# A change to a kernel

A Trainium2 kernel in Tile. Each change is traced through the code before it is run; then its result is given, and at the end why.

## The inputs

From the reference program:

~~~python
D_MODEL = 1024
BATCH = 1
SEQ = 512
DEPTH = 1
CHUNK = 64
ROPE_THETA = 10000.0
RMS_EPS = 1e-6
NEG_INF = -1e30
A_HEADS = 8
A_HEAD_DIM = 64
A_WIDTH = A_HEADS * A_HEAD_DIM
IDX_HEADS = 8
IDX_DIM = 64
IDX_ROPE_DIM = 32
TOPK_MAX = 256
SPARSE_Q_BLOCK = 32
B_HEADS = 8
B_NOPE_DIM = 64
B_ROPE_DIM = 32
B_QK_DIM = B_NOPE_DIM + B_ROPE_DIM
B_V_DIM = 64
B_WIDTH = B_HEADS * B_V_DIM
Q_LORA = 384
KV_LORA = 256
DENSE_Q_BLOCK = 128
D_MIX = A_WIDTH + B_WIDTH
IN_SPLITS = (A_WIDTH, A_WIDTH, A_WIDTH, A_WIDTH, IDX_HEADS * IDX_DIM, IDX_DIM, IDX_HEADS,
             Q_LORA, KV_LORA, B_ROPE_DIM, B_WIDTH)
D_IN = 4 * A_WIDTH + IDX_HEADS * IDX_DIM + IDX_DIM + IDX_HEADS + Q_LORA + KV_LORA + B_ROPE_DIM + B_WIDTH
kernel_name = "hybrid_dsa_mla_parallel_heads"
_drawn_inputs = setup_inputs
def setup_inputs(seed: int = 0) -> dict:
    key = jax.random.key(seed)
    ks = jax.random.split(key, 12)
    f32 = jnp.float32
    def gain(k, n):
        return 1.0 + 0.02 * jax.random.normal(k, (DEPTH, n), f32)
    x = jax.random.normal(ks[0], (BATCH, SEQ, D_MODEL), f32)
    norm_gain = gain(ks[1], D_MODEL)
    w_in = jax.random.normal(ks[2], (DEPTH, D_MODEL, D_IN), f32) * D_MODEL ** -0.5
    a_q_norm = gain(ks[3], A_HEAD_DIM)
    a_k_norm = gain(ks[4], A_HEAD_DIM)
    b_q_latent_norm = gain(ks[5], Q_LORA)
    b_kv_latent_norm = gain(ks[6], KV_LORA)
    w_uq = jax.random.normal(ks[7], (DEPTH, Q_LORA, B_HEADS * B_QK_DIM), f32) * Q_LORA ** -0.5
    w_ukv = jax.random.normal(ks[8], (DEPTH, KV_LORA, B_HEADS * (B_NOPE_DIM + B_V_DIM)), f32) * KV_LORA ** -0.5
    b_q_norm = gain(ks[9], B_QK_DIM)
    b_k_norm = gain(ks[10], B_QK_DIM)
    w_out = jax.random.normal(ks[11], (DEPTH, D_MIX, D_MODEL), f32) * D_MIX ** -0.5
    return {"x": x, "norm_gain": norm_gain, "w_in": w_in, "a_q_norm": a_q_norm,
            "a_k_norm": a_k_norm, "b_q_latent_norm": b_q_latent_norm,
            "b_kv_latent_norm": b_kv_latent_norm, "w_uq": w_uq, "w_ukv": w_ukv,
            "b_q_norm": b_q_norm, "b_k_norm": b_k_norm, "w_out": w_out}
def setup_inputs(seed=0):
    import zlib
    import numpy as np
    out = dict(_drawn_inputs(seed))
    spreads = {}
    factors = {'norm_gain': 6.317,
     'a_q_norm': 8.0,
     'a_k_norm': 8.0,
     'b_q_latent_norm': 8.0,
     'b_kv_latent_norm': 8.0,
     'b_q_norm': 8.0,
     'b_k_norm': 8.0}
    for name, (base, spread) in spreads.items():
        noise = np.random.default_rng([zlib.crc32(name.encode()), seed]).standard_normal(out[name].shape)
        drawn = base * np.exp(spread * noise) if base else spread * noise
        out[name] = __import__('jax').numpy.asarray(drawn.astype(out[name].dtype))
    for name, factor in factors.items():
        out[name] = (out[name] * factor).astype(out[name].dtype)
    return out
~~~

## The kernel

This version passes the check below.

~~~python
from contextlib import ExitStack
import numpy as np
import concourse.bass as bass
import concourse.tile as tile
from concourse import mybir
from concourse._compat import with_exitstack
F32 = mybir.dt.float32
F32R = mybir.dt.float32r
AF = mybir.ActivationFunctionType
OP = mybir.AluOpType
AX = mybir.AxisListType
S = 512
D = 1024
NT = S // 128
EPS = 1e-6
NEG = -1e30
TOPK = 128
COL = {"q_a": 0, "k_a": 512, "v_a": 1024, "g_a": 1536, "q_i": 2048, "k_i": 2560,
       "c_q": 2632, "c_kv": 3016, "k_rope": 3272, "g_b": 3304}
def constants():
    pos = np.arange(S, dtype=np.float32)
    def table(d):
        half = d // 2
        freqs = np.power(10000.0, -np.arange(half) * 2.0 / d).astype(np.float32)
        ang = (pos[:, None] * freqs[None, :]).astype(np.float64)
        c, s = np.cos(ang), np.sin(ang)
        t = np.stack([np.concatenate([c, c], 1), np.concatenate([-s, s], 1)], 1)
        return t.reshape(NT, 128, 2, d).transpose(1, 2, 0, 3).reshape(128, -1).astype(np.float32)
    q = np.arange(128)
    mask = np.where((q[None, :] // 64) <= (q[:, None] // 64), 0.0, NEG).astype(np.float32)
    wide = np.concatenate([np.zeros((128, 384), np.float32), mask], 1)
    return np.ascontiguousarray(
        np.concatenate([table(64), table(32), np.eye(128, dtype=np.float32), wide], 1))
AHEAD = 8
BANKS = {"mm": 3, "tr": 2, "sc": 2, "pv": 1}
LAG_KI = 7500
LAG_SMALL = 2500
LAG_QI = 3000
LAG_SCALE = 4200
LAG_QA = 6800
LAG_KA = 10500
KEEP_QI = 5
KEEP_GATE = 9
KEEP_QK = 9
KEEP_LATENT = 9
KEEP_EXP = 4
KEEP_UP = 4
WARM = 11
TK = (2, 5, 5, 13, 12, 6)
I0, I1, I2 = 9, 5, 20
B0, B1, B2, B3, B4 = 9, 84, 23, 11, 7
F0 = 6
A0, A1, OA = 2, 62, 18
W_A = (3, 2, 2)
STEPS_B = [("q", 0, 3), ("t", 1, 2), ("q", 0, 2), ("v", -2, 0), ("p", -1, 0), ("q", 0, 1), ("v", -2, 1),
           ("t", 1, 1), ("q", 0, 0), ("p", -1, 1), ("t", 1, 0), ("p", -1, 2)]
STEPS_A = [("q", 0, 3), ("q", 0, 2), ("v", -2, 0), ("v", -2, 1), ("q", 0, 1), ("p", -1, 1), ("p", -1, 0),
           ("q", 0, 0), ("p", -1, 2)]
DRAIN_B = [("p", 0, 2), ("v", -1, 0), ("p", 0, 0), ("v", -1, 1), ("p", 0, 1), ("v", 0, 0), ("v", 0, 1)]
DRAIN_A = [("v", -1, 0), ("p", 0, 0), ("v", -1, 1), ("p", 0, 1), ("v", 0, 0), ("p", 0, 2), ("v", 0, 1)]
TURN_BANK = ("pv", "tr", "tr")
PT_BANK_B = ("tr", "mm", "tr")
PT_BANK_A = ("mm", "tr", "tr")
Z_POOL_B, Z_POOL_A = (1, 3), (3, 0)
@with_exitstack
def layer(ctx: ExitStack, tc: tile.TileContext, x, norm_gain, w_in, a_q_norm, a_k_norm, b_q_latent,
          b_kv_latent, w_uq, w_ukv, b_q_norm, b_k_norm, w_out, cst, out):
    nc = tc.nc
    P = ctx.enter_context(tc.tile_pool(name="sb", bufs=1))
    PS = ctx.enter_context(tc.tile_pool(name="ps", bufs=1, space=bass.MemoryType.PSUM))
    ctx.enter_context(tc.manual_schedule(engines={mybir.EngineType.PE}))
    E = lambda e: nc.gpsimd if e == "P" else nc.vector
    BUFS = {"tmp": 5, "sml": 12, "b8": 4, "qk8": 4, "V": 2, "gm": 11, "bq": 2, "pt2": 4, "pt1": 4, "wst": 3, "wh": 9,
            "wl": 9, "z0": 2, "z1": 2, "z2": 2, "z3": 2, "m8": 4}
    def sb(tag, shape, dt=F32, name=None):
        return P.tile(list(shape), dt, name=name or tag, tag=tag, bufs=BUFS[tag])
    def tmp(shape=(128, 512)):
        return sb("tmp", shape)
    def small(n):
        return sb("sml", (128, n))
    def psum(tag):
        return PS.tile([128, 512], F32, name=tag, tag=tag, bufs=BANKS[tag])
    def f32(ap):
        return ap.bitcast(F32)
    def rows(ap, n):
        return bass.AP(tensor=ap.tensor, offset=ap.offset, ap=[[0, 128], [1, n]])
    def tok(t):
        return slice(t * 128, t * 128 + 128)
    clock = [0.0]
    waiting = []
    def matmul(o, l, r, start, stop):
        nc.tensor.matmul(o, l, r, start=start, stop=stop)
        clock[0] += max(r.shape[-1], 128) * 0.417
    def transpose(o, i, idn):
        nc.tensor.transpose(o, i, idn)
        clock[0] += 107.0
    def later(ns, fn, served=False):
        waiting.append((clock[0] + ns, len(waiting), fn, served))
    def serve(served=True):
        due = [w for w in waiting if w[0] <= clock[0] and w[3] == served]
        if due:
            w = min(due, key=lambda e: e[:2])
            waiting.remove(w)
            w[2]()
        return due
    def tick():
        while serve(False):
            pass
    def settle():
        while waiting:
            w = min(waiting, key=lambda e: e[:2])
            waiting.remove(w)
            w[2]()
    def run(g):
        for _ in g:
            tick()
    def take(g, n):
        for _ in range(n):
            if next(g, None) is None:
                return
            yield 1
    def weave(*streams):
        live = [[g, n, 0] for g, n in streams]
        while live:
            s = min(live, key=lambda e: e[2] / e[1])
            if next(s[0], None) is None:
                live.remove(s)
            s[2] += 1
            tick()
    def low(g, offset):
        while True:
            with tc.high_priority(offset=-offset):
                if next(g, None) is None:
                    return
            yield 1
    def mm3(o, lh, ll, rh, rl, first, last):
        matmul(o, lh, rh, first, False)
        matmul(o, lh, rl, False, False)
        matmul(o, ll, rh, False, last)
    def mm3w(o, lh, ll, rh, rl, first, last):
        matmul(o, lh, rh, first, False)
        matmul(o, ll, rh, False, False)
        matmul(o, lh, rl, False, last)
    def mm2(o, l, rh, rl, first, last):
        matmul(o, l, rh, first, False)
        matmul(o, l, rl, False, last)
    xv = x.rearrange("(t p) d -> p t d", p=128)
    xin = [sb("qk8", (128, 2, D), name=f"xin{i}") for i in range(2)]
    ident = P.tile([128, 128], F32, name="ident")
    grow = sb("z0", (128, 128), name="grow")
    wst = sb("qk8", (128, 8, 104), name="smw")
    wv = w_in.rearrange("(k p) c -> p k c", p=128)
    SWH, SWL = sb("V", (128, 8, 104), F32R, "swh"), sb("V", (128, 8, 104), F32R, "swl")
    for t in range(NT):
        nc.sync.dma_start(xin[t // 2][:, t % 2], xv[:, t])
    for a in range(0, 8, 4):
        ks = slice(a, a + 4)
        nc.sync.dma_start(wst[:, ks, 0:32], wv[:, ks, 3272:3304])
        nc.sync.dma_start(wst[:, ks, 32:104], wv[:, ks, 2560:2632])
    nhalf = P.tile([128, 8], F32, name="nhalf")
    nc.gpsimd.memset(nhalf, -0.5)
    epsc = P.tile([128, 1], F32, name="epsc")
    nc.gpsimd.memset(epsc, EPS)
    def rsqrt(dst, src):
        return nc.gpsimd.tensor_tensor(dst, src, nhalf[:, :src.shape[-1]], op=OP.pow)
    copies, subs, dsubs, used = [], [], [], [0]
    def after(v, u):
        tc.add_manual_dep(v.ins, u.ins.name, mybir.DependencyInfo(
            mybir.DependencyClass.NoSync, mybir.DependencyReason.DATA), reason="order")
    def chain(*ins):
        for v, u in zip(ins[1:], ins):
            after(v, u)
    zero = sb("pt2", (128, 512), name="zero")
    nc.vector.memset(zero, 0.0)
    warm = psum("tr")
    for _ in range(WARM):
        matmul(warm, zero[:, 0:128].bitcast(F32R), zero.bitcast(F32R), True, True)
    wake = P.tile([128, 1], F32, name="wake")
    wake_ = nc.scalar.activation(wake, epsc, AF.Square)
    for d in (nc.scalar.dma_start(ident, cst[:, 768:896]),
              nc.scalar.dma_start(grow[0:8], norm_gain.rearrange("(k p) -> k p", p=128)),
              nc.scalar.dma_start(grow[8:11], b_q_latent.rearrange("(k p) -> k p", p=128)),
              nc.scalar.dma_start(grow[11:13], b_kv_latent.rearrange("(k p) -> k p", p=128))):
        after(d, wake_)
    def first(ins, m):
        for c in copies[used[0] + 1 + m:]:
            after(c, ins)
    plan, where, done = [], {}, []
    IN = {"q_a": 0, "k_a": 512, "v_a": 1024, "g_a": 1536, "q_i": 2048, "g_b": 3304}
    def weight(name, eng="P", high="A"):
        part = None
        if "/" in name:
            name, part = name.split("/")
        if name in IN:
            w, k0, k1, c, n = w_in, 0, 8, IN[name], 512
        elif name == "c_q":
            w, k0, k1, c, n = w_in, 0, 8, 2632, 384
        elif name == "c_kv":
            w, k0, k1, c, n = w_in, 0, 8, 3016, 256
        elif name[:3] == "ukv":
            w, k0, k1, c, n = w_ukv, 0, 2, 512 * int(name[3]), 512
        elif name[:2] == "uq":
            w, k0, k1, c, n = w_uq, 0, 3, 384 * int(name[2]), 384
        else:
            k0, k1 = {"ob": (4, 8), "oa": (0, 3), "oz": (3, 4)}[name[:2]]
            w, c, n = w_out, 512 * int(name[2]), 512
        ks = list(range(k0, k1))
        if part:
            a, b = part.split(":")
            ks = ks[int(a):int(b)]
        for i, k in enumerate(ks):
            where[name, k - k0] = len(plan)
            plan.append((w, k, c, n, eng[i % len(eng)], high[i % len(high)]))
    def chunk(w, k, c, n, eng, he):
        st = sb("wst", (128, n))
        nc.sync.dma_start(st, w[k * 128:(k + 1) * 128, c:c + n])
        h = sb("wh", (128, n), F32R)
        l = sb("wl", (128, n), F32R)
        if he == "A":
            copies.append(nc.scalar.copy(h, st))
        else:
            E(he).tensor_copy(h, st)
        i = E(eng).tensor_tensor(l, st, f32(h), op=OP.subtract)
        (subs if eng == "P" else dsubs).append(i)
        return h, l
    def wt(name, i):
        j = where[name, i]
        used[0] = max(used[0], j)
        while len(done) < min(len(plan), j + AHEAD):
            done.append(chunk(*plan[len(done)]))
        return done[j]
    weight("q_i", "PPPD")
    weight("c_kv", "P")
    weight("c_q", "D")
    for n in ("g_b/0:2", "ukv0", "g_b/2:3", "uq0", "g_b/3:5", "ukv1", "g_b/5:6", "uq1", "g_b/6:8"):
        weight(n, "P")
    for n in ("g_a", "q_a", "k_a", "v_a", "ob0", "ob1", "oa0", "oa1", "oz0", "oz1"):
        weight(n, *{'oa1': ('PPPD', 'AD'), 'oz1': ('PPPD',)}.get(n, "P"))
    def tok_jobs(name, nk, lh, ll, n, tiles, use, c=0, mm3=mm3):
        def job(t):
            def step(a, k):
                h, l = wt(name, k)
                mm3(a[:, :n], lh(k)[:, tok(t)], ll(k)[:, tok(t)], h[:, c:c + n], l[:, c:c + n], k == 0, k == nk - 1)
            return nk, step, lambda a: use(t, a)
        return [job(t) for t in tiles]
    def feat_jobs(name, nk, rh, rl, tiles, use):
        def job(c, m):
            def step(a, k):
                h, l = name(k) if callable(name) else wt(name, k)
                mm3(a[:m], h[:, c:c + m], l[:, c:c + m], rh(k), rl(k), k == 0, k == nk - 1)
            return nk, step, lambda a: use((c, m), a)
        return [job(c, m) for c, m in tiles]
    def stream(jobs, group=2, banks=("mm",), skew=True):
        order, start = [], 0
        for i, (nk, _, _) in enumerate(jobs):
            s = start if skew else start - start % nk
            order += [(s + k, i, k) for k in range(nk)]
            start += nk / group if skew in (True, False) else skew
        acc = {}
        for _, i, k in sorted(order):
            nk, step, use = jobs[i]
            if k == 0:
                acc[i] = psum(banks[i % len(banks)])
            step(acc[i], k)
            if k == nk - 1:
                use(acc.pop(i))
            yield 1
    gains = P.tile([128, 13], F32, name="gains")
    XH = [sb("b8", (128, 4, S), F32R, f"xh{i}") for i in range(2)]
    XL = [sb("b8", (128, 4, S), F32R, f"xl{i}") for i in range(2)]
    def xh(k):
        return XH[k // 4][:, k % 4]
    def xl(k):
        return XL[k // 4][:, k % 4]
    SQ, TTR, POW, SCL = {}, {}, {}, {}
    big = sb("qk8", (128, D), name="big")
    for t in range(NT):
        xt = xin[t // 2][:, t % 2]
        r = small(4)
        if t == 2:
            SQ[t] = nc.scalar.activation(big, xt, AF.Square, scale=D ** -0.5, accum_out=r[:, 0:1])
            add = nc.gpsimd.tensor_tensor(r[:, 2:3], r[:, 0:1], epsc, op=OP.add)
        else:
            sq = tmp(), tmp()
            SQ[t] = nc.scalar.activation(sq[0], xt[:, 0:512], AF.Square, scale=D ** -0.5, accum_out=r[:, 0:1])
            TTR[t] = nc.vector.tensor_tensor_reduce(sq[1], xt[:, 512:], xt[:, 512:], 1.0 / D, EPS, OP.mult, OP.add, r[:, 1:2])
            add = nc.gpsimd.tensor_tensor(r[:, 2:3], r[:, 0:1], r[:, 1:2], op=OP.add)
        POW[t] = add, rsqrt(r[:, 3:4], r[:, 2:3])
        SCL[t] = []
        for xs in (xt[:, 0:512], xt[:, 512:]) if t in (0, 3) else (xt,):
            e = nc.gpsimd if t == 3 else nc.vector
            if t == 3:
                SCL[t].append(e.tensor_scalar(xs, xs, r[:, 3:4], 0.0, op0=OP.mult, op1=OP.add))
            else:
                SCL[t].append(e.tensor_scalar(xs, xs, r[:, 3:4], None, op0=OP.mult))
    gp = psum("sc")
    transpose(gp[:, :13], grow[:13], ident[:13, :13])
    gains_ = nc.scalar.copy(gains, gp[:, :13])
    xb, XA, XD = {}, {}, {}
    def x_turn(t):
        hf = t // 2
        if t % 2 == 0:
            xb[hf] = [psum(b) for b in (("mm", "mm", "mm", "pv"), ("tr", "tr", "sc", "sc"))[hf]]
        for k in range(8):
            c = (k % 2) * 256 + (t % 2) * 128
            transpose(xb[hf][k // 2][:, c:c + 128], xin[hf][:, t % 2, k * 128:k * 128 + 128], ident)
        parts = lambda k: [xb[hf][k // 2][:, (k % 2) * 256:(k % 2) * 256 + 256]] + [
            f(k)[:, hf * 256:hf * 256 + 256] for f in (xh, xl)]
        for b in range(0, 8 if t % 2 else 0, 2):
            for k in (b, b + 1):
                p, h, l = parts(k)
                XA[hf, k] = nc.scalar.activation(h, p, AF.Copy, scale=gains[:, k:k + 1])
            for k in (b, b + 1):
                p, h, l = parts(k)
                XD[hf, k] = nc.vector.scalar_tensor_tensor(l, p, gains[:, k:k + 1], f32(h), op0=OP.mult, op1=OP.subtract)
    cs32 = P.tile([128, 2, NT, 32], F32, name="cs32")
    wide = P.tile([128, 512], F32, name="wide")
    gb = P.tile([128, 2, 96], F32, name="gb")
    ga = P.tile([128, 2, 64], F32, name="ga")
    def table(dst, raw, g, d):
        h = d // 2
        nc.gpsimd.tensor_tensor(dst[:, 0], raw[:, 0], g[:, None, :].to_broadcast([128, NT, d]), op=OP.mult)
        for a, b in ((0, h), (h, 0)):
            nc.gpsimd.tensor_tensor(dst[:, 1, :, a:a + h], raw[:, 1, :, a:a + h],
                                    g[:, None, b:b + h].to_broadcast([128, NT, h]), op=OP.mult)
    TB = [P.tile([128, 2, NT, 32], F32, name=f"tb{i}") for i in range(2)]
    TA = [P.tile([128, 2, NT, 64], F32, name=f"ta{i}") for i in range(2)]
    gcol = P.tile([128, 3], F32, name="gcol")
    def tables():
        raw = tmp((128, 2, NT, 64))
        nc.sync.dma_start(raw, cst[:, 0:512])
        for i in range(2):
            table(TB[i], cs32, gb[:, i, 64:96], 32)
        nc.gpsimd.memset(gcol[:, 0:1], 1.0)
        nc.gpsimd.tensor_tensor(gcol[0:64, 0:1], gcol[0:64, 1:2], gcol[0:64, 2:3], op=OP.mult)
        for i in range(2):
            table(TA[i], raw, ga[:, i], 64)
    def halves(ap):
        return ap.rearrange("p h (s d) -> p h s d", s=2)
    def rope_mul(m1, m2, src, tab, t, heads, d):
        h = d // 2
        nc.vector.tensor_tensor(
            halves(m2), halves(src)[:, :, ::-1, :],
            tab[:, 1, t].rearrange("p (s d) -> p s d", s=2)[:, None].to_broadcast([128, heads, 2, h]), op=OP.mult)
        nc.vector.tensor_tensor(m1, src, tab[:, 0, t][:, None, :].to_broadcast([128, heads, d]), op=OP.mult)
    def split(h, l, p):
        return nc.scalar.copy(h, p), nc.vector.tensor_tensor(l, p, f32(h), op=OP.subtract)
    sm = P.tile([128, NT, 104], F32, name="sm")
    KIH = sb("z3", (128, S), F32R, "kih")
    KIL = sb("z3", (128, S), F32R, "kil")
    def use_small(_, a):
        st = tmp()
        nc.scalar.copy(st[:104], a[:104])
        def turn():
            p = psum("tr")
            for t in range(NT):
                transpose(p[:, t * 104:t * 104 + 104], st[:104, tok(t)], ident[:104, :104])
            nc.scalar.copy(sm.rearrange("p t c -> p (t c)"), p[:, :416])
            p3 = p[:, :416].rearrange("p (t c) -> p t c", t=NT)
            kid = tmp((128, NT, 128))
            k4 = kid.rearrange("p t (u d) -> p t u d", u=2)
            m = tmp((128, NT, 32))
            for u in range(2):
                nc.scalar.copy(k4[:, :, u, 32:64], p3[:, :, 64:96])
            src = p3[:, :, 32:64]
            nc.vector.tensor_tensor(halves(m), halves(src)[:, :, ::-1, :], halves(cs32[:, 1]), op=OP.mult)
            nc.vector.tensor_tensor(src, src, cs32[:, 0], op=OP.mult)
            for u in range(2):
                nc.vector.tensor_tensor(k4[:, :, u, 0:32], src, m, op=OP.add)
            nc.scalar.activation(sm[:, :, 96:104], sm[:, :, 96:104], AF.Copy, scale=512 ** -0.5)
            def turn2():
                p = psum("tr")
                for t in range(NT):
                    transpose(p[:, tok(t)], kid[:, t], ident)
                split(KIH, KIL, p)
            later(LAG_KI, turn2)
        later(LAG_SMALL, turn)
    dve = [None]
    cq, ckv, cqs, ckvs = [], [], [], []
    def latent(a, gcol, hl, sqs, tag):
        h = sb(tag, (128, S), F32R, "lath")
        l = sb(tag, (128, S), F32R, "latl")
        sq = tmp()
        g = gains[:, gcol + len(hl):gcol + len(hl) + 1]
        e = nc.scalar.activation(h, a, AF.Copy, scale=g)
        first(e, KEEP_LATENT)
        after(nc.scalar.activation(sq, a, AF.Square), e)
        dve[0] = nc.vector.scalar_tensor_tensor(l, a, g, f32(h), op0=OP.mult, op1=OP.subtract).ins
        if sqs:
            nc.gpsimd.tensor_tensor(sqs[0], sqs[0], sq, op=OP.add)
        else:
            sqs.append(sq)
        hl.append((h, l))
    def lat_q(_, a):
        latent(a, 8, cq, cqs, "gm")
    def lat_kv(_, a):
        latent(a, 11, ckv, ckvs, "pt2")
    for t in range(3):
        x_turn(t)
    sm_acc = psum("mm")
    def small_step(hf, k):
        c = slice(hf * 256, hf * 256 + 256)
        matmul(sm_acc[:104, c], SWH[:, k], xh(k)[:, c], hf == 0 and k == 0, False)
        matmul(sm_acc[:104, c], SWH[:, k], xl(k)[:, c], False, False)
    SWA, SWD = [], []
    for a in range(0, 8, 4):
        ks = slice(a, a + 4)
        SWA.append(nc.scalar.copy(SWH[:, ks], wst[:, ks]))
    for k in range(4):
        small_step(0, k)
    x_turn(3)
    for k in range(4, 8):
        small_step(0, k)
    for a in range(0, 8, 4):
        ks = slice(a, a + 4)
        SWD.append(nc.vector.tensor_tensor(SWL[:, ks], wst[:, ks], f32(SWH[:, ks]), op=OP.subtract))
    qi_ = stream(tok_jobs("q_i", 8, xh, xl, 512, [1, 2, 3], lambda t, a: use_qi(t, a), mm3=mm3w), 3, ("mm", "mm", "pv"), 0.99)
    for i, ks in enumerate(((0,), (1,), (2, 3), (4, 5), (6, 7))):
        for k in ks:
            small_step(1, k)
        run(take(qi_, min(i + 1, 3)))
        if i == 0:
            xa, xd = [[f[hf, k] for hf in range(2) for k in range(8)] for f in (XA, XD)]
            chain(wake_, SQ[0], SQ[1], gains_, SQ[2], SQ[3], *xa[:2], SWA[0], *xa[2:5], SWA[1], *xa[5:7], copies[0],
                  *xa[7:10], copies[1], *xa[10:12], copies[2], *xa[12:14], copies[3], *xa[14:], copies[4])
            chain(TTR[0], TTR[1], *SCL[0], *SCL[1], TTR[3], *SCL[2], *xd, *SWD, dsubs[0])
            chain(*POW[0], *POW[1], *POW[2], *POW[3], *SCL[3], *subs[:3])
        if i == 2:
            nc.sync.dma_start(cs32, cst[:, 512:768])
    for k in range(8):
        matmul(sm_acc[:104], SWL[:, k], xh(k), False, k == 7)
    nc.sync.dma_start(wide, cst[:, 896:1408])
    for i, (b, a) in enumerate(((b_q_norm, a_q_norm), (b_k_norm, a_k_norm))):
        nc.sync.dma_start(gcol[0:64, 1 + i:2 + i], b[0:64].rearrange("(p o) -> p o", o=1))
        nc.sync.dma_start(gb[:, i], rows(b, 96))
        nc.sync.dma_start(ga[:, i], rows(a, 64))
    use_small(None, sm_acc)
    HALF = slice(0, 64), slice(64, 128)
    QI = [sb("qk8", (128, 4, 384), F32R, f"qi{u}") for u in range(2)]
    def use_qi(t, a):
        q = tmp()
        q3 = q.rearrange("p (h d) -> p h d", h=8)
        m = tmp((128, 8, 32))
        a3 = a.rearrange("p (h d) -> p h d", h=8)
        first(nc.scalar.copy(q3[:, :, 32:64], a3[:, :, 32:64]), KEEP_QI)
        rope_mul(a3[:, :, 0:32], m, a3[:, :, 0:32], cs32, t, 8, 32)
        nc.vector.tensor_tensor(q3[:, :, 0:32], a3[:, :, 0:32], m, op=OP.add)
        def turn():
            p = psum("tr")
            for h in range(4):
                transpose(p[:, tok(h)], q[:, tok(h)], ident)
            p3 = p.rearrange("p (h c) -> p h c", h=4)
            for u in range(2):
                nc.scalar.copy(QI[u][HALF[u], :, tok(t - 1)], p3[HALF[u]])
            for u in range(2):
                a, b = QI[u][HALF[u], :, tok(t - 1)], QI[u][HALF[1 - u], :, tok(t - 1)]
                nc.vector.tensor_tensor(b, p3[HALF[u]], f32(a), op=OP.subtract)
        later(LAG_QI, turn)
    run(qi_)
    with tc.issue_after(subs[-1].ins):
        tables()
    masks = {0: wide[:, 384:512]}
    ACC = {t: P.tile([128, (t + 1) * 128], F32, name=f"acc{t}") for t in (1, 2, 3)}
    def index():
        for t in (3, 2, 1):
            n = (t + 1) * 128
            acc = masks[t] = ACC[t]
            for h in range(8):
                u = h % 2
                p = psum(("sc", "tr")[h % 2])
                matmul(p[:, :n], QI[u][:, h // 2, tok(t - 1)], KIH[:, :n], True, False)
                matmul(p[:, :n], QI[u][:, h // 2, tok(t - 1)], KIL[:, :n], False, True)
                r = p
                nc.scalar.activation(r[:, :n], p[:, :n], AF.Relu)
                w = sm[:, t, 96 + h:97 + h]
                if h == 0:
                    nc.vector.scalar_tensor_tensor(acc, r[:, :n], w, wide[:, 512 - n:], op0=OP.mult, op1=OP.add)
                else:
                    dve[0] = nc.vector.scalar_tensor_tensor(acc, r[:, :n], w, acc, op0=OP.mult, op1=OP.add).ins
                yield 1
    def topk():
        for _ in range(TOPK // 8):
            for t in (3, 2, 1):
                with tc.issue_after(dve[0]):
                    m = sb("m8", (128, 8))
                    nc.vector.max(m, masks[t])
                    dve[0] = nc.vector.match_replace(masks[t], m, masks[t], -3e38).ins
                yield 1
        for t in (1, 2, 3):
            nc.vector.tensor_scalar(masks[t], masks[t], -2e38, NEG, op0=OP.is_gt, op1=OP.mult)
    ix = index()
    lkv = stream(feat_jobs("c_kv", 8, xh, xl, [(0, 128), (128, 128)], lat_kv), 2, ("mm", "pv"), 3)
    lq = stream(feat_jobs("c_q", 8, xh, xl, [(0, 128), (128, 128), (256, 128)], lat_q), 3, ("mm",), True)
    run(take(lkv, I0))
    weave((lkv, 16 - I0), (take(ix, I1), I1))
    weave((take(lq, I2), I2), (ix, 24 - I1))
    tk = topk()
    rl = P.tile([128, 8], F32, name="rl")
    rlx = P.tile([128, 16], F32, name="rlx")
    kr = P.tile([128, NT, 32], F32, name="kr")
    kb = P.tile([128, NT], F32, name="kb")
    t8 = P.tile([128, 16], F32, name="t8")
    def latent_scales():
        for i, (s, n) in ((1, (ckvs[0], 256)), (0, (cqs[0], 384))):
            p = psum("tr")
            for t in range(NT):
                transpose(p[:, tok(t)], s[:, tok(t)], ident)
            c = slice(8 + 4 * i, 12 + 4 * i)
            if i:
                nc.vector.tensor_reduce(t8[:, c], p.rearrange("p (t c) -> p t c", t=NT), axis=AX.X, op=OP.add)
            else:
                m = tmp()
                for t in range(NT):
                    nc.scalar.activation(m[:, tok(t)], p[:, tok(t)], AF.Copy, accum_out=t8[:, 8 + t:9 + t])
            nc.vector.tensor_scalar(t8[:, 4 * i:4 * i + 4], t8[:, c], 1.0 / n, EPS, op0=OP.mult, op1=OP.add)
        rsqrt(rl, t8[:, 0:8])
        nc.scalar.activation(rlx[:, 0:4], rl[:, 0:4], AF.Copy, scale=96 ** -0.5)
        nc.scalar.activation(rlx[:, 8:12], rl[:, 4:8], AF.Copy, scale=0.5)
        nc.scalar.activation(rlx[:, 12:16], rl[:, 0:4], AF.Copy, scale=-(96 ** -0.5))
    weave((lq, 24 - I2), (take(tk, TK[0]), TK[0]))
    gA, gB = [], []
    def gate_jobs(name, res):
        def use(_, a):
            g = sb("gm", (128, S), name="gate")
            first(nc.scalar.activation(g, a, AF.Tanh, scale=0.5), KEEP_GATE)
            dve[0] = nc.vector.scalar_tensor_tensor(g, g, 1.0, a, op0=OP.add, op1=OP.mult).ins
            res.append(g)
        return feat_jobs(name, 8, xh, xl, [(i * 128, 128) for i in range(4)], use)
    gb_ = stream(gate_jobs("g_b", gB), 4, ("pv", "mm", "mm", "mm"), False)
    later(LAG_SCALE, latent_scales)
    weave((take(gb_, 8), 8), (take(tk, TK[1]), TK[1]))
    settle()
    sq = tmp((128, 2, NT, 32))
    ssr = small(4)
    src = sm[:, :, 0:32]
    nc.scalar.activation(sq[:, 0], src, AF.Square)
    nc.vector.tensor_reduce(ssr, sq[:, 0], axis=AX.X, op=OP.add)
    nc.vector.tensor_scalar(kb, ssr, 1.0 / 96, EPS, op0=OP.mult, op1=OP.add)
    nc.vector.tensor_tensor(kr, src, TB[1][:, 0], op=OP.mult)
    nc.vector.tensor_tensor(halves(sq[:, 1]), halves(src)[:, :, ::-1, :], halves(TB[1][:, 1]), op=OP.mult)
    nc.vector.tensor_tensor(kr, kr, sq[:, 1], op=OP.add)
    nc.gpsimd.tensor_tensor(rlx[:, 4:8], t8[:, 4:8], rl[:, 4:8], op=OP.mult)
    nc.gpsimd.tensor_tensor(kb, kb, t8[:, 4:8], op=OP.mult)
    nc.gpsimd.tensor_tensor(kr, kr, rlx[:, 4:8][:, :, None].to_broadcast([128, NT, 32]), op=OP.mult)
    KST, VB, QST = {}, {}, {}
    nqb = P.tile([128, NT, 8], F32, name="nqb")
    def up_kv(hf):
        K = KST[hf] = sb("qk8", (128, NT, 4, 96), name="kst")
        V = VB[hf] = sb("V", (128, NT, 4, 128), F32R, "vb")
        def use(t, a):
            a3 = a.rearrange("p (h d) -> p h d", h=4)
            sq = tmp((128, 4, 64))
            r = small(8)
            first(nc.scalar.activation(sq, a3[:, :, 0:64], AF.Square, scale=96 ** -0.5), KEEP_UP)
            first(nc.scalar.activation(V[:, t, :, 0:64], a3[:, :, 64:128], AF.Copy, scale=rlx[:, 8 + t:9 + t]), KEEP_UP)
            nc.vector.tensor_reduce(r[:, 0:4], sq, axis=AX.X, op=OP.add)
            nc.scalar.activation(r[:, 0:4], r[:, 0:4], AF.Identity, bias=kb[:, t:t + 1])
            nc.vector.scalar_tensor_tensor(V[:, t, :, 64:128], a3[:, :, 64:128], rlx[:, 8 + t:9 + t],
                                           f32(V[:, t, :, 0:64]), op0=OP.mult, op1=OP.subtract)
            rsqrt(r[:, 4:8], r[:, 0:4])
            nc.gpsimd.tensor_tensor(K[:, t, :, 64:96], kr[:, t][:, None, :].to_broadcast([128, 4, 32]),
                                    r[:, 4:8][:, :, None].to_broadcast([128, 4, 32]), op=OP.mult)
            nc.vector.tensor_tensor(K[:, t, :, 0:64], a3[:, :, 0:64],
                                    r[:, 4:8][:, :, None].to_broadcast([128, 4, 64]), op=OP.mult)
        yield from stream(tok_jobs(f"ukv{hf}", 2, lambda k: ckv[k][0], lambda k: ckv[k][1], 512, range(NT), use), 1, ("sc", "tr"))
    def up_q(hf):
        Q = QST[hf] = sb("qk8", (128, NT, 4, 96), name="qst")
        def use(t, a):
            a3 = a[:, :384].rearrange("p (h d) -> p h d", h=4)
            sq = tmp((128, 4, 96))
            r = small(8)
            m = tmp((128, 4, 32))
            first(nc.scalar.activation(sq, a3, AF.Square, scale=rlx[:, t:t + 1]), KEEP_UP)
            first(nc.scalar.copy(Q[:, t, :, 0:64], a3[:, :, 0:64]), KEEP_UP)
            rope_mul(Q[:, t, :, 64:96], m, a3[:, :, 64:96], TB[0], t, 4, 32)
            nc.vector.tensor_reduce(r[:, 0:4], sq, axis=AX.X, op=OP.add)
            nc.scalar.activation(r[:, 0:4], r[:, 0:4], AF.Identity, bias=epsc)
            rsqrt(r[:, 4:8], r[:, 0:4])
            nc.scalar.activation(nqb[:, t, hf * 4:hf * 4 + 4], r[:, 4:8], AF.Copy, scale=rlx[:, 12 + t:13 + t])
            nc.gpsimd.tensor_tensor(Q[:, t, :, 64:96], Q[:, t, :, 64:96], m, op=OP.add)
        yield from stream(tok_jobs(f"uq{hf}", 3, lambda k: cq[k][0], lambda k: cq[k][1], 384, range(NT), use), 1, ("sc", "tr"))
    def up(hf):
        yield from up_kv(hf)
        yield from up_q(hf)
    weave((up(0), 20), (take(gb_, 12), 12), (take(tk, TK[2]), TK[2]))
    weave((up(1), 20), (gb_, 12), (take(tk, TK[3]), TK[3]))
    PTB = [[(0, 0), (0, 1), (0, 2), (0, 3)], [(1, 1), (1, 2), (1, 3), (3, 3)], [(2, 2), (2, 3)]]
    def attention(heads, turn, score, mask, nq, V, gate, finish):
        Z, PT, OV, R = {}, {}, {}, {}
        SP, END = {}, {}
        def qk(h, t):
            n = (t + 1) * 128
            sc = psum("sc")
            score(h, t, sc[:, :n], n)
            z = Z[h, t] = sb(f"z{t}", (128, n))
            if t % 2:
                R[h] = small(6)
            r, i = R[h], t % 2
            m = nc.vector.tensor_tensor_reduce(z, sc[:, :n], mask(t), nq(h, t), 3e38, OP.add, OP.min, r[:, i:i + 1])
            dve[0] = m.ins
            e = nc.scalar.activation(z, z, AF.Exp, bias=r[:, i:i + 1], scale=-1.0, accum_out=r[:, 2 + i:3 + i])
            if not turn:
                first(e, KEEP_EXP)
            if not turn and t == 3:
                if h == 1:
                    after(m, END[0][0])
                    after(e, END[0][1])
                elif h > 1:
                    after(m, SP[h - 2, 0][1])
            if turn and (h, t) == (0, 2):
                after(KSP[1], m)
            if not turn and (h, t) == (0, 0):
                after(VLOW[-1], m)
            if not turn and t == 1:
                after(END[h][0], m)
            if i:
                return
            END[h] = [nc.vector.reciprocal(r[:, 4:6], r[:, 2:4])]
            for u in (t + 1, t):
                z, w = Z[h, u], r[:, 4 + u % 2:5 + u % 2]
                if u in (Z_POOL_B if turn else Z_POOL_A):
                    nc.gpsimd.tensor_scalar(z, z, w, 0.0, op0=OP.mult, op1=OP.add)
                else:
                    END[h].append(nc.scalar.activation(z, z, AF.Copy, scale=w))
        def pt(h, b):
            p = psum((PT_BANK_B if turn else PT_BANK_A)[b])
            n = len(PTB[b]) * 128
            for i, (j, t) in enumerate(PTB[b]):
                transpose(p[:, tok(i)], Z[h, t][:, tok(j)], ident)
            tag = "pt2" if n == 512 else "pt1"
            ph, pl = sb(tag, (128, n), F32R, "ph"), sb(tag, (128, n), F32R, "pl")
            SP[h, b] = split(ph, pl, p[:, :n])
            if not turn and b == 2:
                for v, u in zip(SP[h, 2], SP[h, 0]):
                    after(v, u)
            PT[h, b] = ph, pl
            if turn and b == 1 and h > 1:
                serve()
        def pv(h, part):
            v = [V(h, j) for j in range(NT)]
            if part == 0:
                OV[h] = psum("pv")
                mm2(OV[h], v[0], *PT[h, 0], True, False)
                return
            o = OV[h]
            h1, l1 = PT[h, 1]
            mm2(o[:, 128:], v[1], h1[:, :384], l1[:, :384], False, False)
            mm2(o[:, 256:], v[2], *PT[h, 2], False, False)
            mm2(o[:, 384:], v[3], h1[:, 384:], l1[:, 384:], False, True)
            if h % 2 == 0:
                OV["ov"] = tmp()
            ov = OV["ov"]
            d, s = (slice(0, 64), slice(64, 128)) if h % 2 == 0 else (slice(64, 128), slice(0, 64))
            nc.scalar.copy(ov[d], o[s])
            nc.vector.tensor_tensor(ov[d], o[d], ov[d], op=OP.add)
            if h % 2:
                eng = nc.vector if not turn and h == n - 1 else (nc.vector if turn else nc.gpsimd)
                eng.tensor_tensor(ov, ov, gate(h // 2), op=OP.mult)
                mh, ml = finish(h // 2)
                nc.scalar.copy(mh, ov)
                eng.tensor_tensor(ml, ov, f32(mh), op=OP.subtract)
        a, n = heads[0], heads[-1] + 1
        fns = dict(q=qk, t=turn, v=pv, p=pt)
        def ops(i):
            for f, d, x in STEPS_B if turn else STEPS_A:
                yield fns[f], i + d, x
        def drain():
            h = n - 1
            for f, d, x in DRAIN_B if turn else DRAIN_A:
                yield fns[f], h + d, x
        for i in range(a, n + 1):
            for f, h, x in ops(i) if i < n else drain():
                if a <= h < n:
                    f(h, x)
                    yield 1
    BT, A, KSP = {}, {}, {}
    KL = P.tile([128, 4, S], F32R, name="kl")
    def turn_b(h, w):
        src, ts = (KST, range(NT)) if w == 2 else (QST, (2 * w, 2 * w + 1))
        n = len(ts) * 128
        p = psum(TURN_BANK[w])
        for i, t in enumerate(ts):
            transpose(p[:96, tok(i)], src[h // 4][:, t, h % 4], ident)
        if w == 2:
            assert not A.get("k_a")
            hl = KL.rearrange("p g c -> p (g c)")[:96, h % 2 * 1024:h % 2 * 1024 + 1024].rearrange("p (u c) -> p u c", u=2)
        else:
            hl = sb("bq", (96, 2, n), F32R, "bhl")
        if w == 2:
            KSP[h] = split(hl[:, 0], hl[:, 1], p[:96, :n])[1]
        else:
            nc.scalar.activation(hl[:, 0], p[:96, :n], AF.Copy, scale=gcol[:96, 0:1])
            nc.vector.scalar_tensor_tensor(hl[:, 1], p[:96, :n], gcol[:96, 0:1], f32(hl[:, 0]), op0=OP.mult, op1=OP.subtract)
        BT[h, w] = hl[:, 0], hl[:, 1]
    def score_b(h, t, o, n):
        (qh, ql), (kh, kl) = BT[h, t // 2], BT[h, 2]
        mm3(o, qh[:, tok(t % 2)], ql[:, tok(t % 2)], kh[:, :n], kl[:, :n], True, True)
    MB = {}
    def finish_b(p):
        if p == 3:
            MB[p] = [sb("bq", (128, S), F32R, x) for x in ("mbh", "mbl")]
        else:
            MB[p] = [sb("gm", (128, S), F32R, x) for x in ("mbh", "mbl")]
        return MB[p]
    att_b = attention(range(8), turn_b, score_b, lambda t: wide[:, 512 - (t + 1) * 128:], lambda h, t: nqb[:, t, h:h + 1],
                      lambda h, j: VB[h // 4][:, j, h % 4], lambda p: gB[p], finish_b)
    DUP = lambda b, a: nc.sync.dma_start(f32(b), f32(a))
    nqa = P.tile([128, NT, 8], F32, name="nqa")
    def proj(name, tab):
        def use(t, a):
            q, m = tmp((128, 8, 64)), tmp((128, 8, 64))
            r = small(16)
            a3 = a.rearrange("p (h d) -> p h d", h=8)
            first(nc.scalar.activation(m, a3, AF.Square, scale=0.125), KEEP_QK)
            nc.vector.tensor_reduce(r[:, 0:8], m, axis=AX.X, op=OP.add)
            rope_mul(q, m, a3, tab, t, 8, 64)
            nc.scalar.activation(r[:, 0:8], r[:, 0:8], AF.Identity, bias=epsc)
            rsqrt(r[:, 8:16], r[:, 0:8])
            (nc.gpsimd if name == "q_a" else nc.vector).tensor_tensor(q, q, m, op=OP.add)
            if name == "q_a":
                nc.scalar.activation(nqa[:, t], r[:, 8:16], AF.Copy, scale=-0.125)
            else:
                dve[0] = nc.vector.tensor_tensor(q, q, r[:, 8:16][:, :, None].to_broadcast([128, 8, 64]), op=OP.mult).ins
            def turn():
                p = psum("sc" if name == "q_a" else "tr")
                q2 = q.rearrange("p h d -> p (h d)")
                for i in range(4):
                    transpose(p[:, tok(i)], q2[:, tok(i)], ident)
                if name not in A:
                    A[name] = [sb("qk8", (128, 4, S), F32R, f"{name}{u}") for u in range(2)]
                hi = q2.bitcast(F32R)
                lo = sb("tmp", (128, 512), F32R, "qlo") if name == "q_a" else None
                nc.scalar.copy(hi, p)
                l3 = lo.rearrange("p (h c) -> p h c", h=4) if lo is not None else KL[:, :, tok(t)]
                h3 = hi.rearrange("p (h c) -> p h c", h=4)
                nc.vector.tensor_tensor(l3, p.rearrange("p (h c) -> p h c", h=4), f32(h3), op=OP.subtract)
                for u in range(2):
                    a, b = [A[name][u][HALF[v], :, tok(t)] for v in (u, 1 - u)]
                    DUP(a, h3[HALF[u]])
                    DUP(b, (l3 if name == "q_a" else h3)[HALF[u]])
            later(LAG_QA if name == 'q_a' else LAG_KA, turn, name == "q_a")
        return tok_jobs(name, 8, xh, xl, 512, range(NT), use)
    VA, VLOW = {}, []
    def proj_v():
        def use(t, a):
            a3 = a.rearrange("p (h d) -> p h d", h=8)
            if t % 2 == 0:
                VA[t // 2] = sb("V", (128, 2, 8, 128), F32R, "va")
            v = VA[t // 2][:, t % 2]
            nc.scalar.activation(v[:, :, 0:64], a3, AF.Copy, scale=0.5)
            VLOW.append(nc.vector.scalar_tensor_tensor(v[:, :, 64:128], a3, 0.5, f32(v[:, :, 0:64]),
                                                       op0=OP.mult, op1=OP.subtract))
            dve[0] = VLOW[-1].ins
        return tok_jobs("v_a", 8, xh, xl, 512, range(NT), use)
    fb = stream(gate_jobs("g_a", gA) + proj("q_a", TA[0]) + proj("k_a", TA[1]) + proj_v(), skew=True)
    for i, w in enumerate((2, 1, 0)):
        run(take(fb, W_A[i]))
        turn_b(0, w)
    run(take(fb, 8 - sum(W_A)))
    weave((take(att_b, B0), B0), (take(fb, F0), F0))
    weave((take(att_b, B1 - B0), B1 - B0), (take(fb, 56 - F0), 56 - F0), (take(tk, TK[4]), TK[4]))
    weave((att_b, 100 - B1), (take(fb, B2), B2))
    waiting[:] = [w[:3] + (False,) for w in waiting]
    weave((take(fb, 40 - B2 - 8 + B3), 32 - B2 + B3), (take(tk, TK[5]), TK[5]))
    weave((take(fb, 32 - B3 - B4), 32 - B3 - B4), (tk, 48 - sum(TK)))
    MAH = sb("b8", (128, 4, S), F32R, "mah")
    MAL = sb("b8", (128, 4, S), F32R, "mal")
    QZ = [sb("tmp", (128, S), F32R, "qz") for _ in range(2)]
    def fill_qz(h):
        g, u = h // 2, h % 2
        DUP(QZ[u][HALF[u]], A["q_a"][u][HALF[u], g])
    for u in range(2):
        nc.gpsimd.memset(f32(QZ[u][HALF[1 - u]]), 0.0)
        fill_qz(u)
    def score_a(h, t, o, n):
        g, u = h // 2, h % 2
        matmul(o, A["q_a"][u][:, g, tok(t)], A["k_a"][u][:, g, :n], True, False)
        matmul(o, QZ[u][:, tok(t)], KL[:, g, :n], False, True)
        if t == 2 and 0 < h < 7:
            fill_qz(h + 1)
    att_a = attention(range(8), None, score_a, lambda t: masks[t], lambda h, t: nqa[:, t, h:h + 1],
                      lambda h, j: VA[j // 2][:, j % 2, h], lambda p: gA[p], lambda p: (MAH[:, p], MAL[:, p]))
    OB = [sb("b8", (128, NT, 512), name="ob") for _ in range(2)]
    ov_ = out.rearrange("(t p) d -> p t d", p=128)
    loads = [(c, t) for c in range(2) for t in range(NT)]
    def load():
        for c, t in loads[:1]:
            nc.sync.dma_start(OB[c][:, t], xv[:, t, c * 512:c * 512 + 512])
            del loads[0]
    load()
    load()
    def out_part(name, nk, mh, ml, last=False):
        jobs = []
        def job(c, t, a, n):
            def use(t, p):
                o = OB[c][:, t, a:a + n]
                nc.vector.tensor_tensor(o, p[:, :n], o, op=OP.add)
                load()
                if last:
                    (nc.scalar if (t + a // 256) % 2 else nc.sync).dma_start(ov_[:, t, c * 512 + a:c * 512 + a + n], o)
            return tok_jobs(f"{name}{c}", nk, mh, ml, n, [t], use, a)
        for c in range(2):
            for t in range(NT):
                if last and c == 1 and t == NT - 1:
                    jobs += job(c, t, 0, 256) + job(c, t, 256, 256)
                else:
                    jobs += job(c, t, 0, 512)
        yield from stream(jobs, skew=False)
    weave((fb, B4), (take(att_a, A0), A0))
    weave((take(att_a, A1 - A0), A1 - A0), (out_part("ob", 4, lambda k: MB[k][0], lambda k: MB[k][1]), 32))
    weave((att_a, 72 - A1), (out_part("oa", 3, lambda k: MAH[:, k], lambda k: MAL[:, k]), OA))
    run(out_part("oz", 1, lambda k: MAH[:, 3], lambda k: MAL[:, 3], True))
_INS = ["x", "norm_gain", "w_in", "a_q_norm", "a_k_norm", "b_q_latent_norm", "b_kv_latent_norm", "w_uq", "w_ukv",
        "b_q_norm", "b_k_norm", "w_out"]
def kernel(**inputs):
    import concourse.bacc as _bacc
    from concourse.bass_utils import run_bass_kernel_spmd as _run
    nc = _bacc.Bacc("TRN2", target_bir_lowering=False, num_devices=1)
    arrays, args = {}, []
    for name in _INS:
        a = np.ascontiguousarray(inputs[name])[0]
        arrays[f"in_{name}"] = a
        args.append(nc.dram_tensor(f"in_{name}", a.shape, mybir.dt.from_np(a.dtype), kind="ExternalInput").ap())
    c = constants()
    arrays["cst"] = c
    args.append(nc.dram_tensor("cst", c.shape, mybir.dt.from_np(c.dtype), kind="ExternalInput").ap())
    args.append(nc.dram_tensor("out", (S, D), F32, kind="ExternalOutput").ap())
    with tile.TileContext(nc, schedule_with_timeline_sim=True) as tc:
        layer(tc, *args)
    r = _run(nc, [arrays], core_ids=[0])
    return r.results[0]["out"].reshape(1, S, D)
~~~

## The check

Each version is built for the chip and then run in the instruction-level simulator with its race detector on. The run must end, and the outputs must be finite and agree with the reference within bounds. A version can fail by a data race, a semaphore race, a deadlock, NaN or inf, wrong values, a read of memory that it has not written, or a refusal by the build. The simulator fills memory that was never written with NaN and refuses most reads of bytes that still belong to an earlier tile. Tile gives a tile its slot at its first write; tiles of one tag take their slots in the order in which the code first writes them, while other ready work may be reordered; a deadlock over slots is found when the kernel is built. The race detector takes semaphore waits and drains, with what follows from them, as order. Queue order serves between TensorE's matmuls and transposes, except in the row-tile case below; on another engine it does not order a compute instruction's write after an earlier compute instruction's read, whatever the distance. It also counts as data races, when nothing orders them, two engines on one PSUM bank and 32-partition quadrant, reads included; two matmuls from different row tiles of one tiling mode into one bank and quadrant; and two Pool instructions in which different Q7 cores both read or both write the same 16 partitions, the cores being counted from each operand's start partition. A wait on an engine's compute instruction covers its earlier compute instructions. Most reads of SBUF or PSUM bytes last written under another tensor's name are refused, padding included.

## Change 1, to the kernel above

~~~diff
--- before.py
+++ after.py
@@ -153,6 +153,8 @@
     SWH, SWL = sb("V", (128, 8, 104), F32R, "swh"), sb("V", (128, 8, 104), F32R, "swl")
     for t in range(NT):
         nc.sync.dma_start(xin[t // 2][:, t % 2], xv[:, t])
+        if t == 1:
+            nc.sync.dma_start(ident, cst[:, 768:896])
     for a in range(0, 8, 4):
         ks = slice(a, a + 4)
         nc.sync.dma_start(wst[:, ks, 0:32], wv[:, ks, 3272:3304])
@@ -177,8 +179,7 @@
         matmul(warm, zero[:, 0:128].bitcast(F32R), zero.bitcast(F32R), True, True)
     wake = P.tile([128, 1], F32, name="wake")
     wake_ = nc.scalar.activation(wake, epsc, AF.Square)
-    for d in (nc.scalar.dma_start(ident, cst[:, 768:896]),
-              nc.scalar.dma_start(grow[0:8], norm_gain.rearrange("(k p) -> k p", p=128)),
+    for d in (nc.scalar.dma_start(grow[0:8], norm_gain.rearrange("(k p) -> k p", p=128)),
               nc.scalar.dma_start(grow[8:11], b_q_latent.rearrange("(k p) -> k p", p=128)),
               nc.scalar.dma_start(grow[11:13], b_kv_latent.rearrange("(k p) -> k p", p=128))):
         after(d, wake_)
@@ -279,13 +280,13 @@
         r = small(4)
         if t == 2:
             SQ[t] = nc.scalar.activation(big, xt, AF.Square, scale=D ** -0.5, accum_out=r[:, 0:1])
-            add = nc.gpsimd.tensor_tensor(r[:, 2:3], r[:, 0:1], epsc, op=OP.add)
+            other = epsc
         else:
             sq = tmp(), tmp()
             SQ[t] = nc.scalar.activation(sq[0], xt[:, 0:512], AF.Square, scale=D ** -0.5, accum_out=r[:, 0:1])
             TTR[t] = nc.vector.tensor_tensor_reduce(sq[1], xt[:, 512:], xt[:, 512:], 1.0 / D, EPS, OP.mult, OP.add, r[:, 1:2])
-            add = nc.gpsimd.tensor_tensor(r[:, 2:3], r[:, 0:1], r[:, 1:2], op=OP.add)
-        POW[t] = add, rsqrt(r[:, 3:4], r[:, 2:3])
+            other = r[:, 1:2]
+        POW[t] = nc.gpsimd.scalar_tensor_tensor(r[:, 3:4], r[:, 0:1], other, nhalf[:, 0:1], op0=OP.add, op1=OP.pow)
         SCL[t] = []
         for xs in (xt[:, 0:512], xt[:, 512:]) if t in (0, 3) else (xt,):
             e = nc.gpsimd if t == 3 else nc.vector
@@ -293,9 +294,6 @@
                 SCL[t].append(e.tensor_scalar(xs, xs, r[:, 3:4], 0.0, op0=OP.mult, op1=OP.add))
             else:
                 SCL[t].append(e.tensor_scalar(xs, xs, r[:, 3:4], None, op0=OP.mult))
-    gp = psum("sc")
-    transpose(gp[:, :13], grow[:13], ident[:13, :13])
-    gains_ = nc.scalar.copy(gains, gp[:, :13])
     xb, XA, XD = {}, {}, {}
     def x_turn(t):
         hf = t // 2
@@ -395,8 +393,12 @@
         latent(a, 8, cq, cqs, "gm")
     def lat_kv(_, a):
         latent(a, 11, ckv, ckvs, "pt2")
-    for t in range(3):
-        x_turn(t)
+    x_turn(0)
+    gp = psum("sc")
+    transpose(gp[:, :13], grow[:13], ident[:13, :13])
+    gains_ = nc.scalar.copy(gains, gp[:, :13])
+    x_turn(1)
+    x_turn(2)
     sm_acc = psum("mm")
     def small_step(hf, k):
         c = slice(hf * 256, hf * 256 + 256)
@@ -414,17 +416,17 @@
     for a in range(0, 8, 4):
         ks = slice(a, a + 4)
         SWD.append(nc.vector.tensor_tensor(SWL[:, ks], wst[:, ks], f32(SWH[:, ks]), op=OP.subtract))
-    qi_ = stream(tok_jobs("q_i", 8, xh, xl, 512, [1, 2, 3], lambda t, a: use_qi(t, a), mm3=mm3w), 3, ("mm", "mm", "pv"), 0.99)
+    qi_ = stream(tok_jobs("q_i", 8, xh, xl, 512, [1, 2, 3], lambda t, a: use_qi(t, a), mm3=mm3w), 3, ("mm", "mm", "pv"), 1.99)
     for i, ks in enumerate(((0,), (1,), (2, 3), (4, 5), (6, 7))):
         for k in ks:
             small_step(1, k)
-        run(take(qi_, min(i + 1, 3)))
+        run(take(qi_, i // 2 + 1))
         if i == 0:
             xa, xd = [[f[hf, k] for hf in range(2) for k in range(8)] for f in (XA, XD)]
-            chain(wake_, SQ[0], SQ[1], gains_, SQ[2], SQ[3], *xa[:2], SWA[0], *xa[2:5], SWA[1], *xa[5:7], copies[0],
-                  *xa[7:10], copies[1], *xa[10:12], copies[2], *xa[12:14], copies[3], *xa[14:], copies[4])
-            chain(TTR[0], TTR[1], *SCL[0], *SCL[1], TTR[3], *SCL[2], *xd, *SWD, dsubs[0])
-            chain(*POW[0], *POW[1], *POW[2], *POW[3], *SCL[3], *subs[:3])
+            chain(wake_, SQ[0], SQ[1], SQ[2], gains_, SQ[3], *xa[:2], SWA[0], *xa[2:4], SWA[1], *xa[4:8], copies[0],
+                  *xa[8:10], copies[1], *xa[10:12], copies[2], *xa[12:], copies[3], copies[4])
+            chain(TTR[0], TTR[1], *SCL[0], *SCL[1], TTR[3], *SCL[2], *xd, dsubs[0], *SWD)
+            chain(POW[0], POW[1], POW[2], POW[3], *SCL[3], *subs[:3])
         if i == 2:
             nc.sync.dma_start(cs32, cst[:, 512:768])
     for k in range(8):
@@ -446,7 +448,7 @@
         rope_mul(a3[:, :, 0:32], m, a3[:, :, 0:32], cs32, t, 8, 32)
         nc.vector.tensor_tensor(q3[:, :, 0:32], a3[:, :, 0:32], m, op=OP.add)
         def turn():
-            p = psum("tr")
+            p = psum("tr" if t == 1 else "sc")
             for h in range(4):
                 transpose(p[:, tok(h)], q[:, tok(h)], ident)
             p3 = p.rearrange("p (h c) -> p h c", h=4)
@@ -526,7 +528,7 @@
             dve[0] = nc.vector.scalar_tensor_tensor(g, g, 1.0, a, op0=OP.add, op1=OP.mult).ins
             res.append(g)
         return feat_jobs(name, 8, xh, xl, [(i * 128, 128) for i in range(4)], use)
-    gb_ = stream(gate_jobs("g_b", gB), 4, ("pv", "mm", "mm", "mm"), False)
+    gb_ = stream(gate_jobs("g_b", gB), 4, ("pv", "mm", "mm", "mm"), 0.35)
     later(LAG_SCALE, latent_scales)
     weave((take(gb_, 8), 8), (take(tk, TK[1]), TK[1]))
     settle()
@@ -587,7 +589,7 @@
     PTB = [[(0, 0), (0, 1), (0, 2), (0, 3)], [(1, 1), (1, 2), (1, 3), (3, 3)], [(2, 2), (2, 3)]]
     def attention(heads, turn, score, mask, nq, V, gate, finish):
         Z, PT, OV, R = {}, {}, {}, {}
-        SP, END = {}, {}
+        SP, END, ZM = {}, {}, {}
         def qk(h, t):
             n = (t + 1) * 128
             sc = psum("sc")
@@ -597,16 +599,19 @@
                 R[h] = small(6)
             r, i = R[h], t % 2
             m = nc.vector.tensor_tensor_reduce(z, sc[:, :n], mask(t), nq(h, t), 3e38, OP.add, OP.min, r[:, i:i + 1])
-            dve[0] = m.ins
+            dve[0], ZM[h, t] = m.ins, m
             e = nc.scalar.activation(z, z, AF.Exp, bias=r[:, i:i + 1], scale=-1.0, accum_out=r[:, 2 + i:3 + i])
             if not turn:
                 first(e, KEEP_EXP)
-            if not turn and t == 3:
-                if h == 1:
+            if not turn and h == 1 and t >= 2:
+                after(e, END[0][1])
+                if t == 2:
                     after(m, END[0][0])
-                    after(e, END[0][1])
-                elif h > 1:
-                    after(m, SP[h - 2, 0][1])
+                    after(ZM[h, 3], m)
+            elif not turn and h > 1 and t == 3:
+                after(m, SP[h - 2, 0][1])
+            if not turn and h and t == 0:
+                after(e, SP[h - 1, 0][0])
             if turn and (h, t) == (0, 2):
                 after(KSP[1], m)
             if not turn and (h, t) == (0, 0):
@@ -630,6 +635,8 @@
             tag = "pt2" if n == 512 else "pt1"
             ph, pl = sb(tag, (128, n), F32R, "ph"), sb(tag, (128, n), F32R, "pl")
             SP[h, b] = split(ph, pl, p[:, :n])
+            if not turn:
+                first(SP[h, b][0], KEEP_EXP)
             if not turn and b == 2:
                 for v, u in zip(SP[h, 2], SP[h, 0]):
                     after(v, u)
@@ -704,7 +711,7 @@
         return MB[p]
     att_b = attention(range(8), turn_b, score_b, lambda t: wide[:, 512 - (t + 1) * 128:], lambda h, t: nqb[:, t, h:h + 1],
                       lambda h, j: VB[h // 4][:, j, h % 4], lambda p: gB[p], finish_b)
-    DUP = lambda b, a: nc.sync.dma_start(f32(b), f32(a))
+    DUP = lambda b, a, e=nc.sync: e.dma_start(f32(b), f32(a))
     nqa = P.tile([128, NT, 8], F32, name="nqa")
     def proj(name, tab):
         def use(t, a):
@@ -713,10 +720,11 @@
             a3 = a.rearrange("p (h d) -> p h d", h=8)
             first(nc.scalar.activation(m, a3, AF.Square, scale=0.125), KEEP_QK)
             nc.vector.tensor_reduce(r[:, 0:8], m, axis=AX.X, op=OP.add)
-            rope_mul(q, m, a3, tab, t, 8, 64)
+            c = q if name == "q_a" else a3
+            rope_mul(c, m, a3, tab, t, 8, 64)
             nc.scalar.activation(r[:, 0:8], r[:, 0:8], AF.Identity, bias=epsc)
             rsqrt(r[:, 8:16], r[:, 0:8])
-            (nc.gpsimd if name == "q_a" else nc.vector).tensor_tensor(q, q, m, op=OP.add)
+            (nc.gpsimd if name == "q_a" else nc.vector).tensor_tensor(q, c, m, op=OP.add)
             if name == "q_a":
                 nc.scalar.activation(nqa[:, t], r[:, 8:16], AF.Copy, scale=-0.125)
             else:
@@ -736,8 +744,12 @@
                 nc.vector.tensor_tensor(l3, p.rearrange("p (h c) -> p h c", h=4), f32(h3), op=OP.subtract)
                 for u in range(2):
                     a, b = [A[name][u][HALF[v], :, tok(t)] for v in (u, 1 - u)]
-                    DUP(a, h3[HALF[u]])
-                    DUP(b, (l3 if name == "q_a" else h3)[HALF[u]])
+                    if name == "q_a":
+                        DUP(a, h3[HALF[u]])
+                        DUP(b, l3[HALF[u]])
+                    else:
+                        DUP(a, h3[HALF[u]], nc.scalar if u else nc.sync)
+                        DUP(b, h3[HALF[u]], nc.scalar if u else nc.sync)
             later(LAG_QA if name == 'q_a' else LAG_KA, turn, name == "q_a")
         return tok_jobs(name, 8, xh, xl, 512, range(NT), use)
     VA, VLOW = {}, []
~~~

### Trace

1. The diff, hunk by hunk.
 a. The `ident` DMA moves to sync, after x tile 1, and loses its edge to `wake_`.
 b. For each x tile, Pool add plus pow becomes one `gpsimd.scalar_tensor_tensor`, and `POW[t]` becomes one instruction.
 c. `gp` (tag `sc`) and `gains_` move behind `x_turn(0)`.
 d. The `q_i` skew goes from 0.99 to 1.99, takes become `i // 2 + 1`, and two of the three chains are reordered.
 e. `use_qi` turns for t=2,3 use `sc` instead of `tr`.
 f. The `g_b` stream goes from lockstep to skew 0.35.
 g. Attention A gets new edges (`ZM`, `END`, `SP`), and `first` on the split copies.
 h. `k_a` rope works in place in PSUM.
 i. Half of the `k_a` DUPs go to the scalar queue.

2. Hunk a. Is `ident` written before its first reader? Its first readers are `x_turn(0)` and the `gp` transpose, both traced later; it is its own tile, so the read waits for the DMA. `grow` keeps its edge. Closed.

3. Hunk b. The value is `(r0 + other) ** nhalf`. For t=0,1,3 `other` is `r[:,1:2]`, whose reduction starts at EPS; for t=2 it is `epsc`. Both give mean plus EPS to the power -0.5. All operands are fp32 [128,1] in SBUF, so Pool touches no PSUM. Pool already runs `pow` in `rsqrt` and takes a pointer scalar in `tensor_scalar`. The Trainium skill does not say whether Pool accepts the combined form; a small doubt remains. Column 2 of `r` is now neither written nor read.

4. Hunk c. `sc` has 2 banks: `gp`, then `xb[1][2]`, then `xb[1][3]`, which reuses `gp`'s bank. The PE reaches that at `x_turn(2)`, k=6, and needs `gains_`, which follows `SQ[2]` on ACT. `SQ[2]` follows `wake_`, `SQ[0]` and `SQ[1]` in the chain and needs x tile 2 and `big`. `gains_` needs the PE past `x_turn(0)`, hence `SCL[0]`, which sits before `TTR[3]` on Vector. `TTR[3]` takes the sixth `tmp`, behind `SQ[3]`, behind `gains_`; nothing before it needs it. No cycle.

5. Hunk d, chains. At i=0 one step calls `wt("q_i",0)`, so 8 chunks exist: 8 `copies`, 6 `subs`, 2 `dsubs`. Indices `copies[4]`, `subs[:3]`, `dsubs[0]` exist. `xa` is covered fully: 0-1, 2-3, 4-7, 8-9, 10-11, 12-15. Does `dsubs[0]` before `SWD` close a loop? It needs `copies[3]`, whose `wst` slot (3 of them) needs `copies[0]` and `subs[0]`; those follow `xa[7]` and `SCL[3]`. The SWL matmuls come on the PE after all of it. `small_step(0,0..3)` needs `SWA[0]` and `xa[:4]`, none dependent on `x_turn(3)`. No loop.

6. Hunk d, stream. Starts are 0, 1.99, 3.98; takes are 1+1+2+2+3 = 9 steps, reaching job 0 k=4, so no `use_qi` fires before its `def`. Fifteen steps remain. Job 2 trails job 0 by four; when job 0 asks for chunk 7, chunk 14 is queued for chunk 5's slot, but no matmul needs chunk 14 before job 2 ends. Chunks 0 to 8 fit in 9 slots.

7. Do `tmp` (5) and the lags hold? Let C be the clock at `use_small`. The small turn runs at about C+2562; `use_qi(1)` about C+6193, `use_qi(2)` C+8755, turn 1 C+9395, `use_qi(3)` C+10464, `turn2` due C+10490. The largest live set is `kid`, `q2`, `q3`, `m3`, `raw`: five, and `raw` and `m3` need no PE to be released. Nine `c_kv` steps add about 5765 before the index, so `QI` and `KIH` are written first.

8. Hunk e. The previous `sc` holders are `xb[1][2..3]`, emptied by XA and XD. The next holders are index scores on the later PE. Closed by the in-order release.

9. Hunk f. Interleaved chunks: g_b k0,k1 = 24,25; ukv0 = 26,27; k2 = 28; uq0 = 29-31; k3,k4 = 32,33; ukv1 = 34,35; k5 = 36; uq1 = 37-39; k6,k7 = 40,41. Does a matmul need chunk c before the last use of c-9? The eighth g_b step is now job 0 k2, chunk 28, which needs 19: free. The twentieth is job 0 k5, chunk 36, which needs 27, last used at up step 8; the weave puts this step after up step 19. Chunk 34 needs 25, last used at g_b step 9. In the second weave, chunk 40 needs 31 (finished in up(0)) and 41 needs 32 (job 3 k3, done). Chunks 37-39 need 28-30, done. Each need is met. Four accumulators use `pv` and three `mm`, as many as there are banks.

10. Hunk g. For h=1, t=2 `after(ZM[h, 3], m)` puts m(1,3) behind m(1,2), against trace order. Does score(1,2) need m(1,3)? `sc` has 2 banks: score(1,3) takes score(0,1)'s, score(1,2) takes score(0,0)'s, each freed by m(0,·). So no. Score(1,1) needs a bank afterwards, freed by m(1,2).

11. The shared `R[1]` tile: m(1,3) writes column 1 and is its first writer in the code; m(1,2) writes column 0. Would a whole-tile dependency or the slot rule close a cycle? Columns are disjoint, and region tracking shows in the printed chain: `TTR[1]` reads `xin[0][:,1]` ahead of `SCL[0]`'s write to `xin[0][:,0]`, though traced later. The slot can be given at whichever write is issued first; the next `sml` tile comes later. The builder's lines for that are left out. This is the largest doubt.

12. The other edges: e(1,3) and e(1,2) follow `END[0][1]`, an ACT scale of head 0. e(h,0) follows `SP[h-1,0][0]`, traced just before it. `first` on splits touches only chunks at least used+5; between score(1,3) and score(1,2) the weave puts no `ob` step. No cycle.

13. Hunk h. `rope_mul` reads the reversed halves of `a3` into `m` before overwriting `a3`; the Square read is earlier and tracked. The sum reads one PSUM tensor and `m`; Vector may take one PSUM input. fp32 output, Vector engine, legal.

14. Hunk i. ACT may issue HWDGE copies; these are SBUF to SBUF without cast. Destinations are disjoint halves of `A["k_a"][u]`, and Tile's semaphores guard source and destination; queue order is not relied on.

15. Weighing: no race, unwritten read or wrong value was found. The riskiest new access is the early write of `r[:,0:1]` by m(1,2), with the edge `after(ZM[h, 3], m)`; the two `sc` banks and disjoint columns close it. If it fails, a build-time deadlock is likeliest, then refusal of the Pool form. The forecast is a pass.

Verdict before the run: it passes the check (chance of passing: 75 in 100).

### Result

The version was refused by the build.

~~~text
ValueError: I-113: Engine Pool is invalid for TensorScalarPtr instruction. Must be DVE. A scalar_tensor_tensor runs only on the Vector engine (DVE), and the compiler refuses the program. Use nc.vector.scalar_tensor_tensor
  line 841, in kernel: layer(tc, *args)
  line 289, in layer: POW[t] = nc.gpsimd.scalar_tensor_tensor(r[:, 3:4], r[:, 0:1], other, nhalf[:, 0:1], op0=OP.add, op1=OP.pow)
~~~

## Why change 1 failed

Another version passed the same check. Against the failing version:

~~~diff
--- before.py
+++ after.py
@@ -286,7 +286,7 @@
             SQ[t] = nc.scalar.activation(sq[0], xt[:, 0:512], AF.Square, scale=D ** -0.5, accum_out=r[:, 0:1])
             TTR[t] = nc.vector.tensor_tensor_reduce(sq[1], xt[:, 512:], xt[:, 512:], 1.0 / D, EPS, OP.mult, OP.add, r[:, 1:2])
             other = r[:, 1:2]
-        POW[t] = nc.gpsimd.scalar_tensor_tensor(r[:, 3:4], r[:, 0:1], other, nhalf[:, 0:1], op0=OP.add, op1=OP.pow)
+        POW[t] = nc.gpsimd.tensor_tensor(r[:, 2:3], r[:, 0:1], other, op=OP.add), rsqrt(r[:, 3:4], r[:, 2:3])
         SCL[t] = []
         for xs in (xt[:, 0:512], xt[:, 512:]) if t in (0, 3) else (xt,):
             e = nc.gpsimd if t == 3 else nc.vector
@@ -426,7 +426,7 @@
             chain(wake_, SQ[0], SQ[1], SQ[2], gains_, SQ[3], *xa[:2], SWA[0], *xa[2:4], SWA[1], *xa[4:8], copies[0],
                   *xa[8:10], copies[1], *xa[10:12], copies[2], *xa[12:], copies[3], copies[4])
             chain(TTR[0], TTR[1], *SCL[0], *SCL[1], TTR[3], *SCL[2], *xd, dsubs[0], *SWD)
-            chain(POW[0], POW[1], POW[2], POW[3], *SCL[3], *subs[:3])
+            chain(*POW[0], *POW[1], *POW[2], *POW[3], *SCL[3], *subs[:3])
         if i == 2:
             nc.sync.dma_start(cs32, cst[:, 512:768])
     for k in range(8):
~~~

The message names the line `POW[t] = nc.gpsimd.scalar_tensor_tensor(r[:, 3:4], r[:, 0:1], other, nhalf[:, 0:1], op0=OP.add, op1=OP.pow)`. The call lowers to a TensorScalarPtr instruction on engine Pool, and the build accepts that instruction, when it comes from `scalar_tensor_tensor`, only on DVE. The rule comes from the message: "A scalar_tensor_tensor runs only on the Vector engine (DVE)". The traceback stops at this line in `layer`. Operand shapes, dtypes and memory play no part in it.

Every other `scalar_tensor_tensor` in the kernel is issued as `nc.vector.scalar_tensor_tensor`. On Pool the passing kernel used `tensor_tensor`, `tensor_scalar` and `memset`; the add and the `pow` were two `tensor_tensor` calls.

Hunk 1 of the repair restores those two calls, `nc.gpsimd.tensor_tensor(r[:, 2:3], r[:, 0:1], other, op=OP.add)` and `rsqrt(r[:, 3:4], r[:, 2:3])`. This removes the illegal instruction and is a cure, not a silenced check. Hunk 2 only unpacks the pair again in `chain(*POW[0], *POW[1], *POW[2], *POW[3], *SCL[3], *subs[:3])`.

On a chip. The build refuses this version, so no program exists and nothing reaches a chip.

The trace in hindsight. Step 3 went wrong. It argued that "Pool already runs `pow` in `rsqrt` and takes a pointer scalar in `tensor_scalar`", and left "a small doubt". That showed the ALU operation and the scalar operand to be usable on Pool, but not the instruction form. Legality was assumed by joining two forms that pass separately. The printed code gave a warning: each `scalar_tensor_tensor` of the passing kernel is on `nc.vector`, and the changed line is the only one on `nc.gpsimd`. The absence is a sign, not proof.

Step 15 then ranked a build-time deadlock above the refusal, and step 11 called the shared `R[1]` tile the largest doubt. The repair keeps `after(ZM[h, 3], m)` and passes, so that doubt did not come true.

Step 5 gives "8 `copies`, 6 `subs`, 2 `dsubs`". With `weight("q_i", "PPPD")` over k = 0 to 7, the count is right.

To carry over. When a change moves a fused operation onto another engine, check that this exact instruction form is allowed there; the same ALU operation or pointer scalar in other forms does not show it. A form that the passing kernel issues on one engine only deserves the main doubt, and `scalar_tensor_tensor` is refused on Pool.
